# A change to a kernel

A Trainium2 kernel in raw Bass. Each change is traced through the code before it is run; then its result is given, and at the end why.

## The inputs

From the reference program:

~~~python
D_MODEL = 1024
BATCH = 1
SEQ = 1024
DEPTH = 1
DEC_BATCH = 8
DEC_SEQ = 16
PAST_LEN = 128
CHUNK = 64
EPS = 1e-6
NEG_INF = -1e30
GDN_HEADS = 4
GDN_DK = 128
GDN_DV = 128
GDN_CONV = 4
GDN_QK = GDN_HEADS * GDN_DK
GDN_V = GDN_HEADS * GDN_DV
GDN_CONV_CH = 2 * GDN_QK + GDN_V
SWA_HEADS = 4
SWA_KV_HEADS = 2
SWA_GROUP = SWA_HEADS // SWA_KV_HEADS
SWA_HD = 64
WINDOW = 128
WIN_CHUNKS = WINDOW // CHUNK
SWA_Q = SWA_HEADS * SWA_HD
SWA_KV = SWA_KV_HEADS * SWA_HD
SC_WIDTH = 256
SC_CONV = 3
MEM_TOKENS = 256
MEM_HEADS = 4
MEM_HD = D_MODEL // MEM_HEADS
D_FF = 2816
FFN_CONV = 3
IN_SIZES = (GDN_CONV_CH, GDN_V, GDN_HEADS, GDN_HEADS, SWA_Q, SWA_KV, SWA_KV, SC_WIDTH, SC_WIDTH, SC_WIDTH)
D_IN = GDN_CONV_CH + GDN_V + 2 * GDN_HEADS + SWA_Q + 2 * SWA_KV + 3 * SC_WIDTH
MIX_WIDTH = GDN_V + SWA_Q + SC_WIDTH
kernel_name = "hymba_gdn_swa_shortconv_streaming_step"
~~~

The reference program's inputs, by name, type and shape:

~~~text
x_prompt: float32 [1, 1024, 1024]
x_sample: float32 [8, 16, 1024]
mem_prompt: float32 [1, 256, 1024]
state_gdn: float32 [1, 8, 4, 128, 128]
state_gdn_conv: float32 [1, 8, 3, 1536]
cache_swa_k: float32 [1, 8, 128, 2, 64]
cache_swa_v: float32 [1, 8, 128, 2, 64]
state_sc_conv: float32 [1, 8, 2, 256]
cache_mem_k: float32 [1, 8, 256, 4, 256]
cache_mem_v: float32 [1, 8, 256, 4, 256]
state_ffn_conv: float32 [1, 8, 2, 5632]
norm_mix_g: float32 [1, 1024]
w_in: float32 [1, 1024, 3336]
w_gdn_conv: float32 [1, 4, 1536]
gdn_a_log: float32 [1, 4]
gdn_dt_bias: float32 [1, 4]
gdn_norm_g: float32 [1, 128]
swa_q_norm_g: float32 [1, 64]
swa_k_norm_g: float32 [1, 64]
swa_sinks: float32 [1, 4]
w_sc_conv: float32 [1, 3, 256]
w_o: float32 [1, 1024, 1024]
norm_mem_g: float32 [1, 1024]
mem_in_norm_g: float32 [1, 1024]
w_mq: float32 [1, 1024, 1024]
w_mk: float32 [1, 1024, 1024]
w_mv: float32 [1, 1024, 1024]
mem_q_norm_g: float32 [1, 256]
mem_k_norm_g: float32 [1, 256]
w_mo: float32 [1, 1024, 1024]
norm_ffn_g: float32 [1, 1024]
w_up: float32 [1, 1024, 5632]
w_ffn_conv: float32 [1, 3, 5632]
w_down: float32 [1, 2816, 1024]
~~~

## The kernel

This version passes the check below. Parts that the changes do not touch are left out, as marked.

~~~python
from contextlib import ExitStack
import concourse.bass as bass
from concourse import mybir
F32 = mybir.dt.float32
F32R = mybir.dt.float32r
ALU = mybir.AluOpType
ACT = mybir.ActivationFunctionType
AX = mybir.AxisListType
P = 128
D = 1024
KD = D // P
TP = 1024
NB, TB = 8, 16
TS = NB * TB
T = TP + TS
NT = T // P
# ... lines 17 to 20 left out
HEADS = 4
# ... lines 22 to 28 left out
MEM = 256
SWA_HD = 64
V_MIX, V_MEM, V_MIN, V_FFN, V_MQ, V_GN, V_SQ, V_SK, V_GC, V_SC, V_FC = 0, 8, 16, 24, 32, 34, 35, 36, 37, 85, 91
# ... lines 32 to 42 left out
def over(ap, n):
    return ap.unsqueeze(2).to_broadcast([ap.shape[0], ap.shape[1], n])
def each(ap, n):
    return ap.unsqueeze(1).to_broadcast([ap.shape[0], n, ap.shape[1]])
# ... lines 47 to 57 left out
    def sb(self, name, shape, dt=F32, side="left"):
        return self.stack.enter_context(self.nc.sbuf_tensor(name, shape, dt, side=side))
    def psum(self, name, shape, dt=F32):
        return self.stack.enter_context(self.nc.psum_tensor(name, shape, dt))
    def sem(self, name):
        return self.stack.enter_context(self.nc.semaphore(name))
    def phase(self):
        return Phase(self.nc)
# ... lines 66 to 70 left out
    def sem(self, name):
        s = super().sem(name)
        self.sems.append(s)
        return s
# ... lines 75 to 81 left out
    def block(self):
        self.end_block()
        self.open = self.nc.Block()
        return self.open.__enter__()
# ... lines 86 to 113 left out
    for kind, k in ((0, 6), (1, 4)):
# ... lines 115 to 122 left out
    for kind in range(2):
# ... lines 124 to 131 left out
        self.nc, self.C, self.src, self.sums, self.gain_col = nc, C, src, sums, gain_col
# ... lines 133 to 135 left out
        self.rooted, self.inverted, self.scaled, self.turned, self.high, self.low = (
            ph.sem(f"{tag}_{n}") for n in ("rooted", "inverted", "scaled", "turned", "high", "low"))
# ... lines 138 to 154 left out
    def turn(self, pe, i):
        g, k = divmod(i, KD)
        pe.wait_ge(self.scaled, self.GROUP * (g + 1))
        if i >= self.RING:
            pe.wait_ge(self.low, i - self.RING + 1)
        for j in range(self.GROUP):
            ins = self.nc.tensor.transpose(self.banks[i % self.RING][:, j * P:j * P + P], self.xn[:, g % 2, j, k * P:k * P + P],
                                           self.C.ident[:])
        ins.then_inc(self.turned, 1)
# ... lines 164 to 197 left out
        self.summed, self.vec_copied = ph.sem("nx_summed"), ph.sem("nx_vec_copied")
# ... lines 199 to 316 left out
        self.blk, self.sol_t, self.first = cube(0), cube(1024), cube(2048)
# ... lines 318 to 347 left out
def in_projection(nc, C, A, O, M, hi, lo, weights, spill, scratch, x_tiles):
# ... lines 349 to 360 left out
    with C.phase() as ph:
# ... lines 362 to 366 left out
        flat = xp.rearrange("p a b -> p (a b)")
# ... lines 368 to 408 left out
        block = ph.block()
# ... lines 410 to 771 left out
        def _(dve):
# ... lines 773 to 833 left out
            def normalize(r):
                dve.wait_ge(rooted, r + 1)
                x = row(r)
                nc.vector.scalar_tensor_tensor(x, x, 1.0 if r < HEADS else float(P) ** -0.5, logs[r % 2], ALU.mult, ALU.mult
                                               ).then_inc(normed, 1)
# ... lines 839 to 862 left out
            def eliminate(a, b):
                L, Y = square_of(R.tri), square_of(R.sol)
# ... lines 865 to 870 left out
            def eliminate_sample():
                H = TB
# ... lines 873 to 966 left out
def delta_scan(nc, C, A, O, M, spill, gc_by_head, ahead):
    q, kv, beta, tail, bu, dec = M["q"], M["kv"], M["beta"], M["tail"], M["beta_up"], M["gc_pairs"]
    R = M["blocks"]
    S_TILE = PT
    N = 2 * PT
    with C.phase() as ph:
# ... lines 973 to 977 left out
        X, XT, one = (M["spare"][:, 1024 * i:1024 * i + 1024].rearrange("p (i h c) -> p i h c", i=2, h=HEADS) for i in range(3))
# ... lines 979 to 1018 left out
        block = ph.block()
# ... lines 1020 to 1471 left out
        def _(dve):
# ... lines 1473 to 1483 left out
            def widen(e):
                frm, s0 = (R.first, 0) if e == 0 else (R.sol_t, 4 * (e - 1))
                if e >= 2:
                    dve.wait_ge(solved, 2 * (e - 1))
                mask = C.block_mask[:].rearrange("p (q r) -> p q r", q=4).unsqueeze(1).to_broadcast([P, HEADS, 4, B32])
# ... lines 1489 to 1500 left out
            def sample_u(c):
                now, _ = rows_of(c)
# ... lines 1503 to 1513 left out
            def new_u(e, c):
                n = 2 * (e - 1) + c
                now, _ = rows_of(c)
# ... lines 1517 to 1520 left out
                nc.vector.tensor_tensor(u[now], u0[now, e % 2], banks[c][now], ALU.subtract).then_inc(u_done, 1)
            def new_state(e, c):
# ... lines 1523 to 1525 left out
                nc.vector.tensor_tensor(S[:], Sg[:], banks[2][:], ALU.add).then_inc(s_done, 1)
# ... lines 1527 to 1536 left out
            def sample_state(b):
                dve.wait_ge(sample_product, b + 1)
                dve.wait_ge(sample_decayed, b + 1)
                nc.vector.tensor_tensor(S0[:, b], S0[:, b], banks[7][:], ALU.add).then_inc(sample_done, 1)
            def row_square():
                dve.wait_ge(C.spill_landed, 48)
                dve.wait_ge(qk_done, E_ALL)
                dve.wait_ge(k_turned, E_ALL)
                nc.vector.tensor_tensor(row_squares[2], swa_rows[2][0], swa_rows[2][0], ALU.mult).then_inc(squared_dve, 1)
            def last_scale(e):
                dve.wait_ge(inverted, e + 1)
                dve.wait_ge(o_scaled, e)
                nc.vector.tensor_tensor(on, o[:, e % 2], over(inv[:, e % 2], P), ALU.mult).then_inc(o_scaled, 1)
            def row_normalize(r):
                dve.wait_ge(row_rooted, r + 1)
                x, gain = swa_rows[r]
                nc.vector.scalar_tensor_tensor(x, x, C.vec[:, gain:gain + 1], row_logs[r], ALU.mult, ALU.mult
# ... lines 1554 to 1557 left out
            nc.vector.memset(S[:], 0.0).then_inc(cleared, 1)
# ... lines 1559 to 1568 left out
            for e in range(1, E_ALL):
# ... lines 1570 to 1585 left out
                    row_square()
                if not more:
                    last_scale(e)
                    row_normalize(0)
                    gate(e)
# ... lines 1591 to 1797 stand in the diff
        self.landed = C.sem("swa_past_landed")
        self.A = A
    def load(self, sp):
        for to, name in ((self.k, "cache_swa_k"), (self.v, "cache_swa_v")):
            sp.dma_start(to[:], self.A[name][0].rearrange("b k h d -> k b (h d)")).then_inc(self.landed, 16)
# ... lines 1803 to 1809 left out
def window_and_memory(nc, C, A, O, M, ahead):
    sq, sk, sv = M["swa_q"], M["swa_k"], M["swa_v"]
    mem, mem_in, mem_v, kT, kT_scratch = M["mem"], M["mem_in"], M["mem_v"], M["mem_k_t"], M["mem_k_scratch"]
    scale = float(SWA_HD) ** -0.5
    last = NT - 1
    SAMPLE_AT = 4
    tile_at = list(range(SAMPLE_AT)) + [last] + list(range(SAMPLE_AT, last))
    with C.phase() as ph:
# ... lines 1818 to 1820 left out
        pT = att[:, 2048:4096].rearrange("p (i s c) -> p i s c", i=2, s=8)
        masked_flat = M["spare"][:, 0:2 * NB * P]
        masked = masked_flat.rearrange("p (j b c) -> p j b c", j=2, b=NB)
        kpT = M["spare"][:, 2 * NB * P:3 * NB * P].rearrange("p (b c) -> p b c", b=NB)
        mx, nm, den, rec, es = (ph.sb(f"swa_{n}", [P, 2, HEADS]) for n in ("mx", "nm", "den", "rec", "es"))
# ... lines 1826 to 1829 left out
        a_hi, a_lo = (ph.sb(f"mkv_act_{n}", [P, KD, MEM], F32R) for n in ("hi", "lo"))
# ... lines 1831 to 1833 left out
        work = ph.psum("swa_work", [P, 6, 512])
        s_bank = work[:, 0:4].rearrange("p j c -> p (j c)").rearrange("p (i h c) -> p i h c", i=2, h=HEADS)
        t_bank = work[:, 4:6].rearrange("p j c -> p (j c)").rearrange("p (s c) -> p s c", s=8)
        o_bank = ph.psum("swa_out", [P, 4, P])
        m_bank = ph.psum("mkv_bank", [P, 4, P])
        o_flat, m_flat = (bank[:].rearrange("p s c -> p (s c)") for bank in (o_bank, m_bank))
        (v_turned, v_copied, past_turned, past_copied, rows_turned, rows_copied, cleared, masked_ready, m_turned, m_high, m_low,
         w_high, split_pool, split_dve, multiplied, m_copied, k_squared, k_logged, k_rooted, k_normed, k_turned, k_copied, scored,
# ... lines 1842 to 1849 left out
        EXPS, STEPS = HEADS + 1, 4
        def half(h):
# ... lines 1852 to 1854 left out
        block = ph.block()
        @block.sync
        def _(sp):
            def load_pair(j):
# ... lines 1859 to 1861 left out
                frm = A["w_mv" if hm >= 2 else "w_mk"][0][2 * P * pp:2 * P * pp + 2 * P, 512 * (hm % 2):512 * (hm % 2) + 512]
                sp.dma_start(raw[:, j % RAW_RING], frm.rearrange("(k p) c -> p k c", p=P)).then_inc(w_landed[j % RAW_RING], 16)
# ... lines 1864 to 1868 left out
            sp.wait_ge(rows_copied, 2)
# ... lines 1870 to 1943 left out
            def turn(i):
                pe.wait_ge(p_normed, i + 1)
                if i == 1:
                    pe.wait_ge(past_copied, 1)
                elif i:
                    pe.wait_ge(turned_copied, i)
                else:
                    pe.wait_ge(rows_copied, 2)
                for j in range(2):
                    for h in range(HEADS):
                        ins = nc.tensor.transpose(t_bank[:, 4 * j + h, :], p[:, i % 2, h, P * j:P * j + P], C.ident[:])
                ins.then_inc(turned, 1)
# ... lines 1956 to 2039 left out
            def denominators(i):
                b = i % 2
                dve.wait_ge(exp_done, EXPS * (i + 1))
                nc.vector.tensor_tensor(den[:, b], den[:, b], es[:, b], ALU.add).then_inc(den_step, 1)
                dve.wait_ge(den_step, i + 1)
                if i >= 2:
                    dve.wait_ge(p_normed, i - 1)
                nc.vector.reciprocal(rec[:, b], den[:, b]).then_inc(inverted, 1)
            def output_copy(i):
                t = tile_at[i]
                dve.wait_ge(valued, i + 1)
                nc.vector.tensor_copy(C.mixT[:, 4:6, P * t:P * t + P], o_bank[:, 0:2, :]).then_inc(out_copied, 1)
# ... lines 2052 to 2064 left out
            def copy_keys(n):
                dve.wait_ge(k_turned, n + 1)
                nc.vector.tensor_tensor(kT[:, 2 * n:2 * n + 2, :], work[:, (2 + n) % 4].rearrange("p (a b) -> p a b", a=2),
                                        over(C.vec[:, V_MQ:V_MQ + 2], MEM), ALU.mult).then_inc(k_copied, 1)
# ... lines 2069 to 2137 left out
            def exponentials(i):
                b = i % 2
                act.wait_ge(max_step, STEPS * (i + 1))
                for h in range(HEADS):
                    nc.scalar.activation(p[:, b, h, :], p[:, b, h, :], ACT.Exp, bias=nm[:, b, h:h + 1],
                                         accum_out=den[:, b, h:h + 1]).then_inc(exp_done, 1)
                nc.scalar.activation(es[:, b], es[:, b], ACT.Exp).then_inc(exp_done, 1)
            def copy_turned(i):
                act.wait_ge(turned, i + 1)
                if i >= 2:
                    act.wait_ge(valued, i - 1)
                nc.scalar.activation(pT[:, i % 2], t_bank, ACT.Copy).then_inc(turned_copied, 1)
# ... lines 2150 to 2194 left out
            def normalize(i):
                b = i % 2
                pool.wait_ge(inverted, i + 1)
                nc.gpsimd.tensor_tensor(p[:, b], p[:, b], over(rec[:, b], 256), ALU.mult).then_inc(p_normed, 1)
# ... lines 2199 to 2220 left out
    def __init__(self, C, tag, matrices, side="left"):
# ... lines 2222 to 2237 left out
def row_projection(nc, C, tag, actT, n_tiles, weights, out, sums, residual=None, loaded=False, squares=None, stored=None,
                   stored_too=None, kept=None):
    A_RING, together = 4, 3
    with C.phase() as ph:
# ... lines 2242 to 2246 left out
        summed = ph.sem(f"{tag}_summed")
# ... lines 2248 to 2251 left out
        block = ph.block()
# ... lines 2253 to 2255 left out
        def _(sp):
            if not loaded:
                weights.load_first(sp)
            weights.load_rest(sp, w_split)
            for t, rows in enumerate(residual or ()):
                sp.dma_start(out[:, t, :], rows).then_inc(r_landed[t], 16)
            if stored_too:
                sp.wait_ge(stored_too, 32)
            for t in range(n_tiles if kept else 0):
                sp.wait_ge(freed, 2 * t + 2)
                sp.dma_start(kept[0][t], out[:, t, :]).then_inc(kept[1][t // NP], 16)
# ... lines 2267 to 2315 left out
        def _(pool):
            pool.wait_ge(w_split, 1)
            for k in range(1, KD):
                pool.wait_ge(w_high, k + 1)
                nc.gpsimd.tensor_tensor(w_lo[:, k], weights.at(k), w_hi[:, k].bitcast(F32), ALU.subtract
                                        ).then_inc(w_split, 1)
            for t in range(together, n_tiles):
                pool.wait_ge(act_high, t + 1)
                nc.gpsimd.tensor_tensor(a_lo[:, t % A_RING], act_tile(t), a_hi[:, t % A_RING].bitcast(F32), ALU.subtract
                                        ).then_inc(act_split_later, 1)
        @block.vector
        def _(dve):
# ... lines 2328 to 2333 left out
            for n in range(2 * n_tiles):
                t, half = divmod(n, 2)
# ... lines 2336 to 2340 left out
def query_projection(nc, C, tag, src, src_sums, gain_col, hi, lo, weights, n_tiles, out, inv_norm, beside):
    RING = weights.RING
    with C.phase() as ph:
# ... lines 2344 to 2352 left out
        projected, freed, squared, paired, summed, rooted, inverted = (ph.sem(f"{tag}_{n}") for n in (
            "projected", "freed", "squared", "paired", "summed", "rooted", "inverted"))
        block = ph.block()
        @block.sync
        def _(sp):
            weights.load_first(sp)
            for n in range(RING, n_tiles):
                sp.wait_ge(split, n - RING + 1)
                weights.load(sp, n)
            beside(sp)
        @block.gpsimd
        def _(pool):
            weights.low_parts(nc, pool, n_tiles)
        @block.tensor
        def _(pe):
            def sum_squares(n):
# ... lines 2369 to 2377 left out
                ins.then_inc(summed, 1)
# ... lines 2379 to 2396 left out
        def _(act):
# ... lines 2398 to 2412 left out
            act.wait_ge(summed, n_tiles // 2 + 1)
            nc.scalar.activation(root[:], sums[:], ACT.Sqrt, scale=1.0 / 256, bias=C.eps[:, 0:1]).then_inc(rooted, 1)
        @block.vector
        def _(dve):
            norm.on_vector(dve)
            for n in range(n_tiles):
                h = n // 2
                dve.wait_ge(freed, n + 1)
                if n >= 2:
                    if n % 2:
                        dve.wait_ge(summed, h)
                    else:
                        dve.wait_ge(paired, h)
                nc.vector.tensor_tensor(squares[:, n % 2, :], out[:, n, :], out[:, n, :], ALU.mult).then_inc(squared, 1)
                if n % 2 and h < HEADS - 1:
                    dve.wait_ge(squared, n + 1)
                    nc.vector.tensor_tensor(squares[:, 1, :], squares[:, 0, :], squares[:, 1, :], ALU.add).then_inc(paired, 1)
            dve.wait_ge(rooted, 1)
# ... lines 2431 to 2545 stand in the diff
HALF_K = KD // 2
class PairWeights:
    def __init__(self, C, A):
        self.raw = C.sb("up_raw", [P, 2, KD, P])
        self.sums = C.sb("up_sums", [P, 3, HALF_K, P])
# ... lines 2551 to 2560 left out
def ffn(nc, C, A, O, h, parts, weights):
# ... lines 2562 to 2568 left out
    with C.phase() as ph:
        w_hi, w_lo = weights.hi, weights.lo
        flat = h[:].rearrange("p t d -> p (t d)")
        at_xp, at_d, at_a, at_y = 0, 3 * D, 3 * D + 4 * 512, NT * D - 2 * L
        xp, y = (flat[:, at:at + 2 * L].rearrange("p (s c) -> p s c", s=2) for at in (at_xp, at_y))
        d_raw = flat[:, at_d:at_d + 4 * 512].rearrange("p (r c) -> p r c", c=512)
        a = flat[:, at_a:at_a + T]
        old = flat[:, 2 * L:2 * L + 32 * NF].rearrange("p (f i) -> p f i", i=16)
        back = flat[:, 0:3 * D].rearrange("p (r t d) -> p r t d", r=2, t=NP)
        rows_at = flat[0:18, at_a:at_a + 512 * ROW_SLOTS].rearrange("p (r c) -> p r c", c=512)
# ... lines 2579 to 2584 left out
        b11_full, b21_full = (flat[:, 6 * D + n * HALF_K * TC:6 * D + (n + 1) * HALF_K * TC].rearrange("p (k c) -> p k c", k=HALF_K)
# ... lines 2586 to 2595 left out
        (rooted, inverted, scaled, turned, high, low, staged, formed_t1, formed_t3, formed_t2, formed_t4, high_t, low_t_pool,
         low_t_dve) = (
            ph.sem(f"nf_{n}") for n in ("rooted", "inverted", "scaled", "turned", "high", "low", "staged", "formed_t1",
# ... lines 2599 to 2608 left out
        d_high, d_split, a_high, a_split, fed, down, added, back_landed, rows_turned, rows_copied = (
            ph.sem(f"f_{n}") for n in ("d_high", "d_split", "a_high", "a_split", "fed", "down", "added", "back_landed",
                                       "rows_turned", "rows_copied"))
        block = ph.block()
        def slot(i, n):
# ... lines 2614 to 2619 left out
        def direct(i):
# ... lines 2621 to 2639 left out
        def rows_step(n):
            u, half, g, f = unit(n)
            m = f // 2 + ROW_SLOTS * (u // 2)
            return m if u in (1, 3) and f % 2 == 0 and f < 2 * ROW_SLOTS and m < NF // 2 else None
        def weight_step(n):
            u, half, g, f = unit(n)
            return f if u == 0 else NF + f if u == 2 else None
        @block.sync
        def _(sp):
            for s in (G, V):
                weights.load(sp, s, 0)
            def load_weights(i):
                half, f = divmod(i, NF)
# ... lines 2653 to 2735 left out
            def turn(i):
                g, k = divmod(i, KD)
                pe.wait_ge(scaled, NP * (g + 1))
                if i >= 4:
                    pe.wait_ge(low, min(order_of(i - 4), 2 * KD))
                if i >= 2 * KD + 4:
                    pe.wait_ge(formed_t1, i - 2 * KD - 3)
                for j in range(NP):
                    ins = nc.tensor.transpose(banks[:, turn_bank[i % 4], j * P:j * P + P],
                                              h[:, NP * TURNS[g] + j, k * P:k * P + P], C.ident[:])
                ins.then_inc(turned, 1)
# ... lines 2747 to 2941 left out
            def copy_rows(m):
                act.wait_ge(rows_turned, m + 1)
                if m == 0:
                    act.wait_ge(gated, NF)
                    act.wait_ge(a_stored, 16 * NF)
                if m == ROW_SLOTS:
                    for kind in range(2):
                        act.wait_ge(C.ffn_rows_stored[kind], 16 * ROW_SLOTS)
                nc.scalar.activation(rows_at[:, m % ROW_SLOTS], banks[0:18, 2 + m % 2, :], ACT.Copy).then_inc(rows_copied, 1)
# ... lines 2951 to 3297 left out
def program(nc, A, O):
    with ExitStack() as stack:
        C = Ctx(nc, stack)
        C.ident, C.ones = (C.sb(n, [P, P]) for n in ("ident", "ones"))
        C.vec = C.sb("vec", [P, V_ALL])
        C.seq_mask = C.sb("seq_mask", [P, NB])
        C.h_sums = C.sb("h_sums", [P, NT])
        C.a_log, C.dt_bias, C.sinks, C.eps = (C.sb(n, [P, 4]) for n in ("a_log", "dt_bias", "sinks", "eps"))
        C.state_stored, C.window_stored, C.memory_stored, C.y_stored = (
            C.sem(f"{n}_stored") for n in ("state", "window", "memory", "y"))
        C.conv_stored, C.ffn_rows_stored = ([C.sem(f"{n}_stored{i}") for i in range(2)] for n in ("conv", "ffn_rows"))
        C.sc_landed, C.keys_stored = C.sem("sc_landed"), C.sem("keys_stored")
        C.spilled, C.spill_landed = [C.sem(f"spilled{i}") for i in range(2)], C.sem("spill_landed")
        C.mem_landed = [C.sem(f"mem_landed{t}") for t in range(2)]
        x_tiles = [A["x_prompt"][0, P * t:P * t + P, :] for t in range(PT)] + [
            A["x_sample"].rearrange("b t d -> (b t) d")]
        C.ffn_old = nc.dram_tensor("ffn_old_kept", (P, 2 * NF, 16), F32, kind="Internal").ap()
        C.ffn_old_stored = C.sem("ffn_old_stored")
        C.h_kept = nc.dram_tensor("h_kept", (NT, P, D), F32, kind="Internal").ap()
        C.h_stored = [C.sem(f"h_stored{i}") for i in range(NP)]
# ... lines 3318 to 3322 left out
        with ExitStack() as first:
            M = {}
# ... lines 3325 to 3329 left out
            for name, shape in (("upto", [P, 2, P]), ("after", [P, 2, P]), ("block_mask", [P, P]), ("upto_pairs", [P, 2, 64]),
                                ("hide", [P, 3, 256])):
                M[name] = first.enter_context(nc.sbuf_tensor(name, shape, F32))
# ... lines 3333 to 3335 left out
            M["ffn_old"] = keys_values.enter_context(nc.sbuf_tensor("ffn_old", [P, 2 * NF, 16], F32))
# ... lines 3337 to 3409 left out
    arrays, A, O = {}, {}, {}
# ... lines 3411 to 3413 left out
        A[name] = nc.dram_tensor(f"in_{name}", a.shape, _mybir.dt.from_np(a.dtype), kind="ExternalInput").ap()
# ... lines 3415 to 3419 left out
~~~

## The check

Each version is built for the chip and then run in the instruction-level simulator with its race detector on. The run must end, and the outputs must be finite and agree with the reference within bounds. A version can fail by a data race, a semaphore race, a deadlock, NaN or inf, wrong values, a read of memory that it has not written, or a refusal by the build. The simulator fills memory that was never written with NaN and refuses most reads of bytes that still belong to an earlier tile.

## Change 1, to the kernel above

~~~diff
--- before.py
+++ after.py
@@ -1591,207 +1591,6 @@
                 sample_state(e - 1)
             row_normalize(1)
             row_normalize(2)
-def attention(nc, C, tag, scale, hide, sinks, scores, sample_scores, values, dest, loads=None, buffers=None,
-              early=None, sample_copies=None, direct=None, before=None,
-              inv_norm=None):
-    slots, turned_parts, new_scores = sample_scores or (None, None, None)
-    with C.phase() as ph:
-        p = ph.sb(f"{tag}_p", [P, 2, HEADS, 256])
-        pT = ph.sb(f"{tag}_pt", [P, 2, 8, P])
-        mx, nm, den, rec, es = (ph.sb(f"{tag}_{n}", [P, 2, HEADS]) for n in ("mx", "nm", "den", "rec", "es"))
-        factor = ph.sb(f"{tag}_factor", [P, NT, HEADS]) if inv_norm is not None else None
-        B = buffers(ph) if buffers else {}
-        s_bank = ph.psum(f"{tag}_scores", [P, 2, HEADS, 256])
-        t_bank = ph.psum(f"{tag}_turned", [P, 8, P])
-        o_bank = ph.psum(f"{tag}_out", [P, 8, P])
-        names = ("scored", "hidden", "maxed", "max_step", "exp_done", "summed", "normed", "turned", "turned_copied",
-                 "valued", "out_copied", "early", "sample_scored", "sample_copied", "rows_copied", "rows_turned",
-                 "factored")
-        s = {n: ph.sem(f"{tag}_{n}") for n in names}
-        block = ph.block()
-        act_exps = HEADS + (1 if sinks is not None else 0)
-        max_steps = 4 if sinks is not None else 2
-        last = NT - 1
-        @block.sync
-        def _(sp):
-            if loads:
-                loads(sp, B, s)
-        @block.tensor
-        def _(pe):
-            if early:
-                early["pe"](pe, B, s, t_bank, o_bank)
-            def score(t):
-                if t >= 2:
-                    pe.wait_ge(s["hidden"] if hide else s["exp_done"], t - 1 if hide else act_exps * (t - 1))
-                if t < last:
-                    scores(pe, t, s_bank[:, t % 2]).then_inc(s["scored"], 1)
-                    return
-                pe.wait_ge(s["out_copied"], last)
-                if direct:
-                    direct["scores"](pe, B, s, s_bank[:, t % 2], o_bank)
-                    return
-                pe.wait_ge(s["turned_copied"], last)
-                turned_parts(pe, B, s, t_bank, o_bank)
-                pe.wait_ge(s["sample_copied"], 1)
-                for slot, h, half in slots:
-                    ins = nc.tensor.transpose(s_bank[:, t % 2, h, P * half:P * half + P], pT[:, 1 - (last - 1) % 2, slot, :],
-                                              C.ident[:])
-                if new_scores:
-                    ins = new_scores(pe, s_bank[:, t % 2])
-                ins.then_inc(s["scored"], 1)
-            def turn(t):
-                pe.wait_ge(s["normed"], t + 1)
-                if t:
-                    pe.wait_ge(s["turned_copied"], t)
-                for half in range(2):
-                    for h in range(HEADS):
-                        ins = nc.tensor.transpose(t_bank[:, 4 * half + h, :], p[:, t % 2, h, P * half:P * half + P],
-                                                  C.ident[:])
-                ins.then_inc(s["turned"], 1)
-            def output(t):
-                pe.wait_ge(s["turned_copied"], t + 1)
-                if t:
-                    pe.wait_ge(s["out_copied"], t)
-                values(pe, t, pT[:, t % 2], o_bank, B, s).then_inc(s["valued"], 1)
-            score(0)
-            score(1)
-            for t in range(last):
-                turn(t)
-                if t + 2 < last:
-                    score(t + 2)
-                output(t)
-            score(last)
-            turn(last)
-            output(last)
-            if direct:
-                pe.wait_ge(s["rows_copied"], 1)
-                rows = p[:, last % 2].rearrange("p h c -> p (h c)")
-                for f in range(8):
-                    ins = nc.tensor.transpose(t_bank[:, f, :], rows[:, P * f:P * f + P], C.ident[:])
-                ins.then_inc(s["rows_turned"], 1)
-        def output_copy(dve, t):
-            dve.wait_ge(s["valued"], t + 1)
-            to, frm = dest(t, o_bank)
-            nc.vector.tensor_copy(to, frm).then_inc(s["out_copied"], 1)
-        @block.vector
-        def _(dve):
-            if early and "dve" in early:
-                early["dve"](dve, B, s, t_bank, o_bank)
-            if factor is not None:
-                nc.vector.tensor_scalar(factor[:], inv_norm[:], scale, None, ALU.mult).then_inc(s["factored"], 1)
-                dve.wait_ge(s["factored"], 1)
-            def maxima(t):
-                i = t % 2
-                dve.wait_ge(s["scored"], t + 1)
-                if t >= 2:
-                    dve.wait_ge(s["exp_done"], act_exps * (t - 1))
-                src = s_bank[:, i]
-                if hide:
-                    kind = 1 if t == 0 else 2 if t == last else 0
-                    if t >= 2:
-                        dve.wait_ge(s["turned"], t - 1)
-                    nc.vector.scalar_tensor_tensor(p[:, i], s_bank[:, i], scale, each(C.hide[:, kind, :], HEADS),
-                                                   ALU.mult, ALU.add).then_inc(s["hidden"], 1)
-                    dve.wait_ge(s["hidden"], t + 1)
-                    src = p[:, i]
-                nc.vector.tensor_reduce(mx[:, i], src, AX.X, ALU.max).then_inc(s["max_step"], 1)
-                dve.wait_ge(s["max_step"], max_steps * t + 1)
-                if sinks is not None:
-                    nc.vector.tensor_tensor(mx[:, i], mx[:, i], sinks, ALU.max).then_inc(s["max_step"], 1)
-                    dve.wait_ge(s["max_step"], max_steps * t + 2)
-                    if t >= 2:
-                        dve.wait_ge(s["summed"], t - 1)
-                    nc.vector.tensor_tensor(es[:, i], sinks, mx[:, i], ALU.subtract).then_inc(s["max_step"], 1)
-                if factor is not None:
-                    nc.vector.scalar_tensor_tensor(nm[:, i], mx[:, i], -1.0, factor[:, t, :], ALU.mult, ALU.mult
-                                                   ).then_inc(s["max_step"], 1)
-                else:
-                    nc.vector.tensor_scalar(nm[:, i], mx[:, i], -1.0 if hide else -scale, None, ALU.mult
-                                            ).then_inc(s["max_step"], 1)
-            def denominators(t):
-                i = t % 2
-                dve.wait_ge(s["exp_done"], act_exps * (t + 1))
-                if sinks is not None:
-                    nc.vector.tensor_tensor(den[:, i], den[:, i], es[:, i], ALU.add).then_inc(s["maxed"], 1)
-                    dve.wait_ge(s["maxed"], t + 1)
-                if t >= 2:
-                    dve.wait_ge(s["normed"], t - 1)
-                nc.vector.reciprocal(rec[:, i], den[:, i]).then_inc(s["summed"], 1)
-            maxima(0)
-            maxima(1)
-            denominators(0)
-            for t in range(last):
-                if t + 1 < last:
-                    denominators(t + 1)
-                if t:
-                    output_copy(dve, t - 1)
-                if t + 2 < last:
-                    maxima(t + 2)
-            output_copy(dve, last - 1)
-            if sample_copies:
-                sample_copies(dve, B, s, o_bank)
-            maxima(last)
-            denominators(last)
-            if direct:
-                dve.wait_ge(s["valued"], NT)
-                nc.vector.tensor_copy(p[:, last % 2].rearrange("p h c -> p (h c)"), o_bank[:].rearrange("p f c -> p (f c)")
-                                      ).then_inc(s["rows_copied"], 1)
-                dve.wait_ge(s["rows_turned"], 1)
-                to, frm = dest(last, t_bank)
-                nc.vector.tensor_copy(to, frm).then_inc(s["out_copied"], 1)
-            else:
-                output_copy(dve, last)
-        @block.scalar
-        def _(act):
-            if early and "act" in early:
-                early["act"](act, B, s, t_bank, o_bank)
-            if factor is not None:
-                act.wait_ge(s["factored"], 1)
-            def copy_turned(t):
-                act.wait_ge(s["turned"], t + 1)
-                if t >= 2:
-                    act.wait_ge(s["valued"], t - 1)
-                nc.scalar.activation(pT[:, t % 2], t_bank[:], ACT.Copy).then_inc(s["turned_copied"], 1)
-            def exponentials(t):
-                i = t % 2
-                act.wait_ge(s["max_step"], max_steps * (t + 1))
-                if t >= 2:
-                    act.wait_ge(s["turned"], t - 1)
-                    act.wait_ge(s["summed"], t - 1)
-                src = p if hide else s_bank
-                for h in range(HEADS):
-                    nc.scalar.activation(p[:, i, h, :], src[:, i, h, :], ACT.Exp, bias=nm[:, i, h:h + 1],
-                                         scale=factor[:, t, h:h + 1] if factor is not None else 1.0 if hide else scale,
-                                         accum_out=den[:, i, h:h + 1]
-                                         ).then_inc(s["exp_done"], 1)
-                if sinks is not None:
-                    nc.scalar.activation(es[:, i], es[:, i], ACT.Exp).then_inc(s["exp_done"], 1)
-            exponentials(0)
-            for t in range(last):
-                if t + 1 < last:
-                    exponentials(t + 1)
-                copy_turned(t)
-            if not direct:
-                act.wait_ge(s["sample_scored"], 1)
-                act.wait_ge(s["valued"], last - 1)
-                nc.scalar.activation(pT[:, 1 - (last - 1) % 2], t_bank[:], ACT.Copy).then_inc(s["sample_copied"], 1)
-            exponentials(last)
-            copy_turned(last)
-        @block.gpsimd
-        def _(pool):
-            if before:
-                before(pool)
-            if direct:
-                direct["clear"](pool, B)
-            for t in range(NT):
-                if direct and t == last:
-                    direct["masks"](pool, B, s, 0, None)
-                pool.wait_ge(s["summed"], t + 1)
-                nc.gpsimd.tensor_tensor(p[:, t % 2], p[:, t % 2], over(rec[:, t % 2], 256), ALU.mult
-                                        ).then_inc(s["normed"], 1)
-            if direct:
-                pool.wait_ge(s["turned_copied"], NT)
-                direct["masks"](pool, B, s, NB, pT[:, last % 2])
 class WindowPast:
     def __init__(self, C, A):
         self.k, self.v = C.sb("swa_k_past", [P, NB, P]), C.sb("swa_v_past", [P, NB, P])
@@ -2431,115 +2230,242 @@
             nc.vector.reciprocal(inv_norm[:], root[:]).then_inc(inverted, 1)
             dve.wait_ge(inverted, 1)
 def memory_attention(nc, C, A, qT, inv_norm, kT, v, attnT, load_next):
-    def buffers(ph):
-        return {"kb": ph.sb("mem_k_one", [P, 2, 2, D]), "vb": ph.sb("mem_v_one", [P, 2, 2, D]),
-                "kbT": ph.sb("mem_k_one_t", [P, 2, 2, MEM]), "masked": ph.sb("mem_masked", [P, 2, 8, P]),
-                "masked_ready": ph.sem("mem_masked_ready"), "cleared": ph.sem("mem_cleared"),
-                "k_landed": [ph.sem(f"mem_k_landed{i}") for i in range(2)],
-                "v_landed": [ph.sem(f"mem_v_landed{i}") for i in range(4)],
-                "k_turned": ph.sem("mem_k_turned"), "k_copied": ph.sem("mem_k_copied"),
-                "k_used": ph.sem("mem_k_used"), "v_used": ph.sem("mem_v_used")}
-    def v_one(B, b):
-        return (B["vb"] if b % 4 < 2 else B["kb"])[:, b % 2]
-    def loads(sp, B, s):
-        def load_k(b):
-            if b >= 2:
-                sp.wait_ge(B["k_turned"], HEADS * (b - 1))
-            sp.dma_start(B["kb"][:, b % 2], A["cache_mem_k"][0, b].rearrange("(t p) h d -> p t (h d)", p=P)
-                         ).then_inc(B["k_landed"][b % 2], 16)
-        def load_v(b):
-            if 2 <= b < 4:
-                sp.wait_ge(B["k_turned"], HEADS * (NB - 3 + b))
-            if b >= 4:
-                sp.wait_ge(B["v_used"], b - 3)
-            sp.dma_start(v_one(B, b), A["cache_mem_v"][0, b].rearrange("(t p) h d -> p t (h d)", p=P)
-                         ).then_inc(B["v_landed"][b % 4], 16)
-        for b in range(2):
-            load_k(b)
-        for b in range(2):
-            load_v(b)
-        for b in range(2, NB):
-            load_k(b)
-        load_next(sp)
-        for b in range(2, NB):
-            load_v(b)
-    def scores(pe, t, out):
-        for h in range(HEADS):
-            for j in range(2):
-                ins = nc.tensor.matmul(out[:, h, :], qT[:, 2 * h + j, P * t:P * t + P], kT[:, 2 * h + j, :],
-                                       start=(j == 0), stop=(j == 1))
-        return ins
-    def clear(pool, B):
-        nc.gpsimd.memset(B["masked"][:], 0.0).then_inc(B["cleared"], 1)
-        pool.wait_ge(B["cleared"], 1)
-    def masks(pool, B, s, first, pT):
-        for n in range(first, first + NB):
-            slot, b = B["masked"][:, n % 2], n % NB
-            if n >= 2:
-                was = (n - 2) % NB
-                pool.wait_ge(B["masked_ready"], n - 1)
-                if n - 2 < NB:
-                    pool.wait_ge(B["k_used"], HEADS * (n - 1))
+    last = NT - 1
+    SAMPLE_AT = 1
+    tile_at = [0, last] + list(range(1, last))
+    with C.phase() as ph:
+        p = ph.sb("ma_p", [P, 2, HEADS, 256])
+        pT = ph.sb("ma_pt", [P, 2, 8, P])
+        mx, nm, den, rec = (ph.sb(f"ma_{n}", [P, 2, HEADS]) for n in ("mx", "nm", "den", "rec"))
+        factor = ph.sb("ma_factor", [P, NT, HEADS])
+        k_one, v_two = ph.sb("mem_k_one", [P, 2, 2, D]), ph.sb("mem_v_one", [P, 2, 2, D])
+        k_one_t = ph.sb("mem_k_one_t", [P, 2, 2, MEM])
+        masked = ph.sb("mem_masked", [P, 2, 8, P])
+        s_bank = ph.psum("ma_scores", [P, 2, HEADS, 256])
+        t_bank = ph.psum("ma_turned", [P, 8, P])
+        o_bank = ph.psum("ma_out", [P, 8, P])
+        (scored, max_step, exp_done, inverted, normed, turned, turned_copied, valued, out_copied, rows_copied, rows_turned,
+         factored, masked_ready, cleared, k_turned, k_copied, k_used, v_used) = (ph.sem(f"ma_{n}") for n in (
+             "scored", "max_step", "exp_done", "inverted", "normed", "turned", "turned_copied", "valued", "out_copied",
+             "rows_copied", "rows_turned", "factored", "masked_ready", "cleared", "k_turned", "k_copied", "k_used", "v_used"))
+        k_landed = [ph.sem(f"mem_k_landed{i}") for i in range(2)]
+        v_landed = [ph.sem(f"mem_v_landed{i}") for i in range(4)]
+        STEPS = 2
+        rows = p[:, SAMPLE_AT % 2].rearrange("p h c -> p (h c)")
+        block = ph.block()
+        def v_one(b):
+            return (v_two if b % 4 < 2 else k_one)[:, b % 2]
+        @block.sync
+        def _(sp):
+            def load_k(b):
+                if b >= 2:
+                    sp.wait_ge(k_turned, HEADS * (b - 1))
+                sp.dma_start(k_one[:, b % 2], A["cache_mem_k"][0, b].rearrange("(t p) h d -> p t (h d)", p=P)
+                             ).then_inc(k_landed[b % 2], 16)
+            def load_v(b):
+                if 2 <= b < 4:
+                    sp.wait_ge(k_turned, HEADS * (NB - 3 + b))
+                if b >= 4:
+                    sp.wait_ge(v_used, b - 3)
+                sp.dma_start(v_one(b), A["cache_mem_v"][0, b].rearrange("(t p) h d -> p t (h d)", p=P)
+                             ).then_inc(v_landed[b % 4], 16)
+            for b in range(4):
+                load_k(b)
+            for b in range(2):
+                load_v(b)
+            for b in range(4, NB):
+                load_k(b)
+            for b in range(2, NB):
+                load_v(b)
+            load_next(sp)
+        @block.tensor
+        def _(pe):
+            def sample_scores(out):
+                for m in range(HEADS * NB + 2):
+                    if m >= 2:
+                        b, h = divmod(m - 2, HEADS)
+                        pe.wait_ge(masked_ready, b + 1)
+                        pe.wait_ge(k_copied, m - 1)
+                        for j in range(2):
+                            ins = nc.tensor.matmul(out[:, h, :], masked[:, b % 2, 2 * h + j, :], k_one_t[:, m % 2, j, :],
+                                                   start=(b == 0 and h % 2 == 0 and j == 0), stop=(b == NB - 1 and j == 1),
+                                                   skip_group_check=True)
+                        ins.then_inc(k_used, 1)
+                    if m < HEADS * NB:
+                        b, h = divmod(m, HEADS)
+                        if h == 0:
+                            pe.wait_ge(k_landed[b % 2], 16 * (b // 2 + 1))
+                        if m >= 2:
+                            pe.wait_ge(k_copied, m - 1)
+                        for j in range(2):
+                            for kt in range(2):
+                                ins = nc.tensor.transpose(o_bank[:, 4 * (m % 2) + 2 * j + kt, :],
+                                                          k_one[:, b % 2, kt, P * (2 * h + j):P * (2 * h + j) + P], C.ident[:])
+                        ins.then_inc(k_turned, 1)
+                pe.wait_ge(k_used, HEADS * NB)
+                pe.sem_inc(scored, 1)
+            def score(i):
+                t = tile_at[i]
+                if i >= 2:
+                    pe.wait_ge(exp_done, HEADS * (i - 1))
+                if t == last:
+                    sample_scores(s_bank[:, i % 2])
+                    return
+                for h in range(HEADS):
+                    for j in range(2):
+                        ins = nc.tensor.matmul(s_bank[:, i % 2, h, :], qT[:, 2 * h + j, P * t:P * t + P], kT[:, 2 * h + j, :],
+                                               start=(j == 0), stop=(j == 1))
+                ins.then_inc(scored, 1)
+            def turn(i):
+                pe.wait_ge(normed, i + 1)
+                if i:
+                    pe.wait_ge(turned_copied, i)
+                for half in range(2):
+                    for h in range(HEADS):
+                        ins = nc.tensor.transpose(t_bank[:, 4 * half + h, :], p[:, i % 2, h, P * half:P * half + P], C.ident[:])
+                ins.then_inc(turned, 1)
+            def turn_rows():
+                pe.wait_ge(rows_copied, 1)
+                for f in range(8):
+                    ins = nc.tensor.transpose(o_bank[:, f, :], rows[:, P * f:P * f + P], C.ident[:])
+                ins.then_inc(rows_turned, 1)
+            def output(i):
+                t, now = tile_at[i], pT[:, i % 2]
+                if i:
+                    pe.wait_ge(out_copied, i)
                 else:
-                    pool.wait_ge(B["v_used"], n - 1 - NB)
-                nc.gpsimd.memset(slot[:, :, TB * was:TB * was + TB], 0.0)
-            frm = qT[:, :, TP + TB * b:TP + TB * b + TB] if pT is None else pT[:, :, TB * b:TB * b + TB]
-            nc.gpsimd.tensor_copy(slot[:, :, TB * b:TB * b + TB], frm).then_inc(B["masked_ready"], 1)
-    def sample_scores(pe, B, s, out, o_bank):
-        for m in range(HEADS * NB + 2):
-            if m >= 2:
-                b, h = divmod(m - 2, HEADS)
-                pe.wait_ge(B["masked_ready"], b + 1)
-                pe.wait_ge(B["k_copied"], m - 1)
-                for j in range(2):
-                    ins = nc.tensor.matmul(out[:, h, :], B["masked"][:, b % 2, 2 * h + j, :], B["kbT"][:, m % 2, j, :],
-                                           start=(b == 0 and h % 2 == 0 and j == 0), stop=(b == NB - 1 and j == 1),
-                                           skip_group_check=True)
-                ins.then_inc(B["k_used"], 1)
-            if m < HEADS * NB:
-                b, h = divmod(m, HEADS)
-                if h == 0:
-                    pe.wait_ge(B["k_landed"][b % 2], 16 * (b // 2 + 1))
-                for j in range(2):
-                    for kt in range(2):
-                        ins = nc.tensor.transpose(o_bank[:, 4 * (m % 2) + 2 * j + kt, :],
-                                                  B["kb"][:, b % 2, kt, P * (2 * h + j):P * (2 * h + j) + P], C.ident[:])
-                ins.then_inc(B["k_turned"], 1)
-        pe.wait_ge(B["k_used"], HEADS * NB)
-        pe.sem_inc(s["scored"], 1)
-    def sample_copies(dve, B, s, o_bank):
-        for m in range(HEADS * NB):
-            dve.wait_ge(B["k_turned"], m + 1)
-            if m >= 2:
-                dve.wait_ge(B["k_used"], m - 1)
-            nc.vector.tensor_tensor(B["kbT"][:, m % 2], o_bank[:, 4 * (m % 2):4 * (m % 2) + 4, :].rearrange(
-                "p (j k) c -> p j (k c)", j=2), over(C.vec[:, V_MQ:V_MQ + 2], MEM), ALU.mult).then_inc(B["k_copied"], 1)
-    def values(pe, t, pT, out, B, s):
-        if t < NT - 1:
-            for h in range(HEADS):
-                for j in range(2):
-                    f = 2 * h + j
-                    for kt in range(2):
-                        ins = nc.tensor.matmul(out[:, f, :], v[:, kt, P * f:P * f + P], pT[:, 4 * kt + h, :],
-                                               start=(kt == 0), stop=(kt == 1))
-            return ins
-        rows = out.rearrange("p f c -> p (f c)")
-        for b in range(NB):
-            pe.wait_ge(B["v_landed"][b % 4], 16 * (b // 4 + 1))
-            pe.wait_ge(B["masked_ready"], NB + b + 1)
-            for h in range(HEADS):
-                for kt in range(2):
-                    ins = nc.tensor.matmul(rows[:, MEM * h:MEM * h + MEM], B["masked"][:, b % 2, 4 * kt + h, :],
-                                           v_one(B, b)[:, kt, MEM * h:MEM * h + MEM],
-                                           start=(b == 0 and h % 2 == 0 and kt == 0), stop=(b == NB - 1 and kt == 1),
-                                           skip_group_check=True)
-            if b < NB - 1:
-                ins.then_inc(B["v_used"], 1)
-        return ins
-    def dest(t, o_bank):
-        return attnT[:, :, P * t:P * t + P], o_bank[:]
-    attention(nc, C, "ma", 1.0 / 16, False, None, scores, None, values, dest, loads, buffers, None, sample_copies,
-              {"scores": sample_scores, "clear": clear, "masks": masks}, None, inv_norm)
+                    pe.wait_ge(k_copied, HEADS * NB)
+                if t == last:
+                    flat = o_bank[:].rearrange("p f c -> p (f c)")
+                    for b in range(NB):
+                        pe.wait_ge(v_landed[b % 4], 16 * (b // 4 + 1))
+                        pe.wait_ge(masked_ready, NB + b + 1)
+                        for h in range(HEADS):
+                            for kt in range(2):
+                                ins = nc.tensor.matmul(flat[:, MEM * h:MEM * h + MEM], masked[:, b % 2, 4 * kt + h, :],
+                                                       v_one(b)[:, kt, MEM * h:MEM * h + MEM],
+                                                       start=(b == 0 and h % 2 == 0 and kt == 0), stop=(b == NB - 1 and kt == 1),
+                                                       skip_group_check=True)
+                        if b < NB - 1:
+                            ins.then_inc(v_used, 1)
+                    ins.then_inc(valued, 1)
+                    return
+                pe.wait_ge(turned_copied, i + 1)
+                for h in range(HEADS):
+                    for j in range(2):
+                        f = 2 * h + j
+                        for kt in range(2):
+                            ins = nc.tensor.matmul(o_bank[:, f, :], v[:, kt, P * f:P * f + P], now[:, 4 * kt + h, :],
+                                                   start=(kt == 0), stop=(kt == 1))
+                ins.then_inc(valued, 1)
+            score(0)
+            score(1)
+            for i in range(NT):
+                turn(i)
+                if i == SAMPLE_AT + 1:
+                    turn_rows()
+                if i + 2 < NT:
+                    score(i + 2)
+                output(i)
+        @block.vector
+        def _(dve):
+            def copy_keys():
+                for m in range(HEADS * NB):
+                    dve.wait_ge(k_turned, m + 1)
+                    if m >= 2:
+                        dve.wait_ge(k_used, m - 1)
+                    nc.vector.tensor_tensor(k_one_t[:, m % 2], o_bank[:, 4 * (m % 2):4 * (m % 2) + 4, :].rearrange(
+                        "p (j k) c -> p j (k c)", j=2), over(C.vec[:, V_MQ:V_MQ + 2], MEM), ALU.mult).then_inc(k_copied, 1)
+            def maxima(i):
+                b = i % 2
+                dve.wait_ge(scored, i + 1)
+                if i >= 2:
+                    dve.wait_ge(exp_done, HEADS * (i - 1))
+                nc.vector.tensor_reduce(mx[:, b], s_bank[:, b], AX.X, ALU.max).then_inc(max_step, 1)
+                dve.wait_ge(max_step, STEPS * i + 1)
+                nc.vector.scalar_tensor_tensor(nm[:, b], mx[:, b], -1.0, factor[:, tile_at[i], :], ALU.mult, ALU.mult
+                                               ).then_inc(max_step, 1)
+            def denominators(i):
+                dve.wait_ge(exp_done, HEADS * (i + 1))
+                if i >= 2:
+                    dve.wait_ge(normed, i - 1)
+                nc.vector.reciprocal(rec[:, i % 2], den[:, i % 2]).then_inc(inverted, 1)
+            def output_copy(i):
+                t = tile_at[i]
+                dve.wait_ge(valued, i + 1)
+                if t == last:
+                    nc.vector.tensor_copy(rows, o_bank[:].rearrange("p f c -> p (f c)")).then_inc(rows_copied, 1)
+                    dve.wait_ge(rows_turned, 1)
+                nc.vector.tensor_copy(attnT[:, :, P * t:P * t + P], o_bank[:]).then_inc(out_copied, 1)
+            nc.vector.tensor_scalar(factor[:], inv_norm[:], 1.0 / 16, None, ALU.mult).then_inc(factored, 1)
+            dve.wait_ge(factored, 1)
+            maxima(0)
+            denominators(0)
+            copy_keys()
+            maxima(1)
+            for i in range(NT):
+                if i + 1 < NT:
+                    denominators(i + 1)
+                if i:
+                    output_copy(i - 1)
+                if i + 2 < NT:
+                    maxima(i + 2)
+            output_copy(NT - 1)
+        @block.scalar
+        def _(act):
+            def copy_turned(i):
+                act.wait_ge(turned, i + 1)
+                if i >= 2:
+                    act.wait_ge(valued, i - 1)
+                nc.scalar.activation(pT[:, i % 2], t_bank[:], ACT.Copy).then_inc(turned_copied, 1)
+            def exponentials(i):
+                b = i % 2
+                act.wait_ge(max_step, STEPS * (i + 1))
+                if i >= 2:
+                    act.wait_ge(turned, i - 1)
+                    act.wait_ge(inverted, i - 1)
+                if i == SAMPLE_AT + 2:
+                    act.wait_ge(rows_turned, 1)
+                for h in range(HEADS):
+                    nc.scalar.activation(p[:, b, h, :], s_bank[:, b, h, :], ACT.Exp, bias=nm[:, b, h:h + 1],
+                                         scale=factor[:, tile_at[i], h:h + 1], accum_out=den[:, b, h:h + 1]
+                                         ).then_inc(exp_done, 1)
+            act.wait_ge(factored, 1)
+            exponentials(0)
+            for i in range(NT):
+                if i + 1 < NT:
+                    exponentials(i + 1)
+                copy_turned(i)
+        @block.gpsimd
+        def _(pool):
+            def mask(n, frm):
+                slot, b = masked[:, n % 2], n % NB
+                if n >= 2:
+                    was = (n - 2) % NB
+                    pool.wait_ge(masked_ready, n - 1)
+                    if n - 2 < NB:
+                        pool.wait_ge(k_used, HEADS * (n - 1))
+                    else:
+                        pool.wait_ge(v_used, n - 1 - NB)
+                    nc.gpsimd.memset(slot[:, :, TB * was:TB * was + TB], 0.0)
+                nc.gpsimd.tensor_copy(slot[:, :, TB * b:TB * b + TB], frm[:, :, TB * b:TB * b + TB]).then_inc(masked_ready, 1)
+            def normalize(i):
+                pool.wait_ge(inverted, i + 1)
+                nc.gpsimd.tensor_tensor(p[:, i % 2], p[:, i % 2], over(rec[:, i % 2], 256), ALU.mult).then_inc(normed, 1)
+            nc.gpsimd.memset(masked[:], 0.0).then_inc(cleared, 1)
+            pool.wait_ge(cleared, 1)
+            for n in range(2):
+                mask(n, qT[:, :, TP:T])
+            normalize(0)
+            for n in range(2, NB):
+                mask(n, qT[:, :, TP:T])
+            normalize(1)
+            normalize(2)
+            pool.wait_ge(turned_copied, SAMPLE_AT + 1)
+            for n in range(NB, 2 * NB):
+                mask(n, pT[:, SAMPLE_AT % 2])
+            for i in range(3, NT):
+                normalize(i)
 A11, A12, S2, S3, S1, A22, A21, S4 = range(8)
 C1, C2, B11, B21, T2, T3, T1, T4, B22 = range(9)
 SLOT_PARTS = (B11, B21, T2, T3, T1, C1, C2, T4, B22)
~~~

### Trace

1. Hunks.
- Hunk 1 deletes the generic `attention`, with its tiles, banks and semaphores.
- Hunk 2 inlines it into `memory_attention`. The sample tile moves from position 8 to position 1 (`tile_at = [0, 8, 1..7]`, NT = 9, NB = 8, HEADS = 4). It touches `p`, `pT`, `masked`, `k_one`, `v_two`, `k_one_t`, `s_bank` (4 banks), `t_bank` (2), `o_bank` (2). Load order changes, `turn_rows` now writes `o_bank`, and `sample_scores` gains a `k_copied` wait.

2. Removal and space. `window_and_memory` has its own printed engine bodies, and the only printed call of `attention` goes with hunk 2. The tiles keep their shapes, `es` is dropped, and PSUM is 4 + 2 + 2 = 8 banks. `act.wait_ge(factored, 1)` survives.

3. Engine orders.
- PE: score0, sample_scores, turn0, score2, output0, turn1, score3, output1, turn2, turn_rows, score4, output2, and so on.
- DVE: max0, den0, copy_keys, max1, den1, max2, den2, out0, max3, den3, out1, max4, den4, out2.
- ACT: exp0, exp1, copy0, exp2, copy1, exp3, copy2, exp4.
- Pool: masks 0–1, norm0, masks 2–7, norm1, norm2, a wait `turned_copied >= 2`, masks 8–15, norm3 onward.

4. Does the opening make progress? score0, max0, exp0, den0 and norm0 chain without a cycle. `load_k(2)` needs `k_turned >= 4`, `load_k(3)` needs 8, `load_k(7)` needs 24. `k_turned` reaches 8 at m = 7, which needs `masked_ready >= 2` and `k_copied >= 6`, both available. mask(2) needs `k_used >= 4`, reached at m = 5; its first use is m = 10. `load_v(2)` needs `k_turned >= 28`: `k_one[:, 0]` last holds batch 6, turned at m = 24..27, so 28 is right. `load_v(3)` needs 32. The sample scores end with `k_used = 32` and `scored = 2`.

5. Trip 0. max1, exp1 (`exp_done = 8`), den1 and norm1 follow. turn0 needs `normed >= 1`. copy0 gives `turned_copied = 1`. score2 needs `exp_done >= 4`. max2 runs. exp2 needs `max_step >= 6`, `turned >= 1`, `inverted >= 1`, all met. den2 gives `inverted = 3`, so norm2 runs. output0 waits `k_copied >= 32`, which frees `o_bank` from the key copies, and `turned_copied >= 1`. out0 gives `out_copied = 1`.

6. Trip 1. turn1 needs `normed >= 2` and `turned_copied >= 1`. copy1 gives `turned_copied = 2`, which releases masks 8 onward. score3 needs `exp_done >= 8` and gives `scored = 4`. max3 runs and `max_step = 8`. Next on DVE is den3: `dve.wait_ge(exp_done, HEADS * (i + 1))` = 16, which needs exp3.

7. What does exp3 wait for? `if i == SAMPLE_AT + 2: act.wait_ge(rows_turned, 1)`, and SAMPLE_AT + 2 = 3. `rows_turned` is incremented only in `turn_rows`, which starts with `pe.wait_ge(rows_copied, 1)`. `rows_copied` is incremented only in `output_copy(i)` for `t == last`, that is out1. In the DVE loop, trip i = 2 issues `denominators(3)` first and `output_copy(1)` second. Checking the loop again: i = 0 gives den1, max2; i = 1 gives den2, out0, max3; i = 2 gives den3, out1, max4. The wait for `exp_done >= 16` therefore stands in front of the copy that increments `rows_copied`.

The cycle is: DVE at den3 waits for `exp_done >= 16` with the count at 12; ACT at exp3 waits for `rows_turned >= 1`; PE at `turn_rows` waits for `rows_copied >= 1`; that increment is behind den3 in the DVE stream. Each wait is on its engine's own instruction stream and no other line increments these semaphores. The cycle closes on every schedule.

8. Does PE even reach `turn_rows`? output1 can run: masks 8 and 9 wait `k_used >= 28` and 32, mask 10 waits `v_used >= 1`, mask 15 waits `v_used >= 6`, `load_v(4..7)` wait `v_used >= 1..4`, and `v_used` climbs to 7. `valued = 2`. turn2 needs `turned_copied >= 2` and `normed >= 3`, both met, so `turned = 3`. PE then stops at `rows_copied`. Pool stops at norm3 on `inverted >= 4`.

9. Is there a race before the hang? Each access up to that point is taken in turn.
- `o_bank` halves in `sample_scores`: transposes at m overwrite half m % 2, read by copy m − 2; `k_copied >= m - 1` covers it. The halves are 4 × 128 fp32 = 2 KiB, separate banks. At m = 0, 1 nothing earlier in the phase touches `o_bank`.
- `k_one_t[:, m % 2]`: the matmul for m − 2 uses slot (m − 2) % 2 = m % 2, and the copy waits `k_used >= m - 1`.
- score2 overwrites `s_bank[:, 0]`, read by max0 and exp0; `exp_done >= 4` follows exp0, which waited on `max_step >= 2`. score3 is the same with 8.
- exp2 writes `p[:, 0]` after `turned >= 1` and `den[:, 0]` after `inverted >= 1`.
- max2 and max3 rewrite `nm` after `exp_done >= 4` and 8.
- den2 rewrites `rec[:, 0]` after `normed >= 1`.
- output1 writes `o_bank` after `out_copied >= 1`.
- turn1 and turn2 write `t_bank` after `turned_copied >= 1` and 2.
- Masks 8–15 read `pT[:, 1]` after `turned_copied >= 2`; its next writer, copy3, is never reached.
- In `mask`, the memset has no increment of its own. For n = 8, `was` = 6 and b = 0, disjoint columns, on the same partitions and cores; the readers wait on the copy that follows. The body is carried over line for line. The simulator's handling of that pair is not stated in the Trainium skill, and the move to position 1 leaves its waits and counts the same.
- `load_v(0)` and `load_v(1)` write `v_two`, untouched before.
None of these shows an unordered pair.

10. Semaphores with several DMAs. `k_landed[0]` takes batches 0, 2, 4, 6, each issued after `k_turned` shows the earlier one consumed, so only one is in flight. `v_landed[b % 4]` is reused after `v_used >= b - 3`. `scored` is incremented by score0's matmul and then by `pe.sem_inc` after `k_used >= 32`; matmuls complete in order according to the Trainium skill's page "PSUM — Partial Sum Buffer", so 1 precedes 2.

11. Accumulation and operands. `start` at h = 0 and h = 2 opens each 2 KiB bank once; h = 1 and 3 overwrite on cleared bits. Pool touches only SBUF. Each DVE instruction has at most one PSUM input. The body of `load_next` is left out.

12. Weighing. The cycle of step 7 is certain and arises on the DVE loop's third trip. No race, unwritten read or refusal was found ahead of it. The run is expected to stop with DVE at den3, ACT at exp3, PE at `turn_rows` and Pool at norm3: a deadlock.

Verdict before the run: it deadlocks (chance of passing: 2 in 100).

### Result

The version deadlocked.

~~~text
DeadlockException: Deadlock detected!
simulate(): machine quiescent with 54 timeline(s) still parked — deadlock:
  core 0 I-9126: parked on SemWait { wait: SyncWait { sync_type: semaphore, id: 232, ant_name: Some("ma_rows_copied"), wait_mode: sem_ge_imm, wait_value: Some(1), wait_reg: None }, receive_overhead_ns: 29 }
  core 0 I-9491: parked on SemWait { wait: SyncWait { sync_type: semaphore, id: 239, ant_name: Some("ma_exp_done"), wait_mode: sem_ge_imm, wait_value: Some(16), wait_reg: None }, receive_overhead_ns: 11 }
  core 0 I-9579: parked on SemWait { wait: SyncWait { sync_type: semaphore, id: 231, ant_name: Some("ma_rows_turned"), wait_mo
~~~

## Trying a fix

Step 7 found this fault. I-9491 is den3 on `ma_exp_done` 16, and I-9126 is `turn_rows` on `ma_rows_copied` 1. I-9579 is exp3 on `ma_rows_turned`; the message is cut inside that line. The repair tried here issues `output_copy(i - 1)` before `denominators(i + 1)`.

~~~diff
--- before.py
+++ after.py
@@ -2405,8 +2405,8 @@
             maxima(1)
             for i in range(NT):
+                if i:
+                    output_copy(i - 1)
                 if i + 1 < NT:
                     denominators(i + 1)
-                if i:
-                    output_copy(i - 1)
                 if i + 2 < NT:
                     maxima(i + 2)
~~~

out1 needs `valued >= 2` and `turn_rows`, which need only den2, norm2, masks 8 to 15 and turn2, all reachable before den3. `rows_turned` then frees exp3. On other trips out(i-1) needs copy_turned(i-1), which follows exp(i), whose maxima ran two trips earlier, so no new cycle forms. Every wait and count stays. The remaining risk is a race or wrong value after trip 2 that the hang hid, or something in `load_next`, whose place moved. Chance of passing: 88 in 100.

The patched version passed the check.

The swap cures the hang, and the trips past it showed no second fault in the simulator; it was not run on a chip. The order matters at trip 2 only. The swap also changes it on six other trips, so by the printed waits a swap at `i == SAMPLE_AT + 1` alone would break the cycle; that version was not run. The forecast's "need only" is false: `output(1)` also waits for `out_copied >= 1` and `v_landed`. At trip 1, maxima(1) ran before the loop, not "two trips earlier".

## Why change 1 failed

An engine issues its instructions in program order, so an increment queued behind a blocked wait cannot release that wait, even through two other engines. In the earlier kernel the sample tile came last, so no exponentials followed it and the scalar engine had no wait on the row transposes.

A chip would hang too (not run): the Trainium skill's page "Debugging Trainium Hangs" names unsatisfiable semaphore waits as a cause of hangs.

The trace in hindsight. Step 7 decided the case by running the vector loop by hand, and step 8 correctly placed the tensor engine. The counts in steps 4, 8 and 10 (24, 28, 32, `v_used` reaching 7) hold on recount. Step 2 rested on left-out lines for other callers of `attention`, and step 11 left the unprinted `load_next` open; the patched version shows neither as a fault in the simulator. Step 9's doubt about the memset and copy in `mask` is settled for the simulator only, since the patched version keeps those lines. Step 9 claims to take each access in turn, but its list is partial: the in-place writes of `normalize` to `p`, for one, are missing. It also says that the body of `mask` is carried over line for line, but the source operand is now passed in as `frm` and sliced differently; the waits and their counts are the same. Step 9 stopped at the hang, so the later trips rest on the run.

To carry over. When a software-pipelined loop gains a wait, for instance because a special tile moved into its middle and a reused slot must be guarded, write out each engine's order for the trips around it. Check that the increment the new wait depends on is not queued behind a wait that needs the guarded step.
